# A change to a kernel

A Trainium2 kernel in raw Bass. Each change is traced through the code before it is run; then its result is given, and at the end why.

## The inputs

From the reference program:

~~~python
D_MODEL = 2048
BATCH = 1
SEQ = 256
DEPTH = 1
ATTN_HEAD_DIM = 128
ATTN_HEADS = D_MODEL // ATTN_HEAD_DIM
ATTN_WIDTH = ATTN_HEADS * ATTN_HEAD_DIM
MOBA_BLOCK = 256
MOBA_TOPK = 3
QUERY_CHUNK = 32
SSM_EXPAND = 2
SSM_INNER = SSM_EXPAND * D_MODEL
SSM_HEAD_DIM = 64
SSM_HEADS = SSM_INNER // SSM_HEAD_DIM
SSM_GROUPS = 8
SSM_STATE = 128
SSM_CONV = 4
SSM_CHUNK = 128
SSM_CONV_DIM = SSM_INNER + 2 * SSM_GROUPS * SSM_STATE
N_BRANCHES = 2
D_FF = 4 * D_MODEL
IN_SPLITS = (ATTN_WIDTH, ATTN_WIDTH, ATTN_WIDTH, SSM_INNER, SSM_CONV_DIM, SSM_HEADS, N_BRANCHES * D_MODEL)
IN_COLS = 3 * ATTN_WIDTH + SSM_INNER + SSM_CONV_DIM + SSM_HEADS + N_BRANCHES * D_MODEL
EPS = 1e-6
NEG_INF = -1e30
kernel_name = "hybrid_moba_ssd_gated_block"
_drawn_inputs = setup_inputs
def setup_inputs(seed: int = 0) -> dict:
    key = jax.random.key(seed)
    ks = jax.random.split(key, 18)
    f32 = jnp.float32
    def normal(k, shape, scale):
        return jax.random.normal(k, shape, f32) * scale
    x = normal(ks[0], (BATCH, SEQ, D_MODEL), 1.0)
    mix_norm_w = 1.0 + normal(ks[1], (DEPTH, D_MODEL), 0.02)
    w_in = normal(ks[2], (DEPTH, D_MODEL, IN_COLS), D_MODEL ** -0.5)
    q_norm_w = 1.0 + normal(ks[3], (DEPTH, ATTN_HEAD_DIM), 0.02)
    k_norm_w = 1.0 + normal(ks[4], (DEPTH, ATTN_HEAD_DIM), 0.02)
    conv_w = normal(ks[5], (DEPTH, SSM_CONV, SSM_CONV_DIM), SSM_CONV ** -0.5)
    conv_b = normal(ks[6], (DEPTH, SSM_CONV_DIM), 0.01)
    dt0 = jnp.exp(jax.random.uniform(ks[7], (DEPTH, SSM_HEADS), f32, math.log(1e-3), math.log(1e-1)))
    dt_bias = dt0 + jnp.log(-jnp.expm1(-dt0))
    a_log = jnp.log(jax.random.uniform(ks[8], (DEPTH, SSM_HEADS), f32, 1.0, 16.0))
    d_skip = 1.0 + normal(ks[9], (DEPTH, SSM_HEADS), 0.02)
    ssm_norm_w = 1.0 + normal(ks[10], (DEPTH, SSM_INNER), 0.02)
    w_attn_out = normal(ks[11], (DEPTH, ATTN_WIDTH, D_MODEL), ATTN_WIDTH ** -0.5)
    w_ssm_out = normal(ks[12], (DEPTH, SSM_INNER, D_MODEL), SSM_INNER ** -0.5)
    w_out = normal(ks[13], (DEPTH, D_MODEL, D_MODEL), D_MODEL ** -0.5)
    mlp_norm_w = 1.0 + normal(ks[14], (DEPTH, D_MODEL), 0.02)
    w_up = normal(ks[15], (DEPTH, D_MODEL, D_FF), D_MODEL ** -0.5)
    w_down = normal(ks[16], (DEPTH, D_FF, D_MODEL), D_FF ** -0.5)
    return {"x": x, "mix_norm_w": mix_norm_w, "w_in": w_in, "q_norm_w": q_norm_w, "k_norm_w": k_norm_w,
            "conv_w": conv_w, "conv_b": conv_b, "dt_bias": dt_bias, "a_log": a_log, "d_skip": d_skip,
            "ssm_norm_w": ssm_norm_w, "w_attn_out": w_attn_out, "w_ssm_out": w_ssm_out, "w_out": w_out,
            "mlp_norm_w": mlp_norm_w, "w_up": w_up, "w_down": w_down}
def setup_inputs(seed=0):
    import zlib
    import numpy as np
    out = dict(_drawn_inputs(seed))
    spreads = {}
    factors = {'mix_norm_w': 3.267,
     'q_norm_w': 8.0,
     'k_norm_w': 8.0,
     'conv_b': 7.886,
     'd_skip': 200.0,
     'ssm_norm_w': 16.128,
     'mlp_norm_w': 10.126}
    for name, (base, spread) in spreads.items():
        noise = np.random.default_rng([zlib.crc32(name.encode()), seed]).standard_normal(out[name].shape)
        drawn = base * np.exp(spread * noise) if base else spread * noise
        out[name] = __import__('jax').numpy.asarray(drawn.astype(out[name].dtype))
    for name, factor in factors.items():
        out[name] = (out[name] * factor).astype(out[name].dtype)
    return out
~~~

## The kernel

This version passes the check below. Parts that the changes do not touch are left out, as marked.

~~~python
import concourse.bass as bass
from concourse import mybir
from contextlib import ExitStack
D = 2048
T = 256
P = 128
NTOK = T // P
HD = 128
NH = D // HD
INNER = 2 * D
SHD = 64
SNH = INNER // SHD
GROUPS = 8
HG = SNH // GROUPS
GW = INNER // GROUPS
NST = 128
# ... lines 17 to 22 left out
COLS = 512
KT = D // P
UK = 2
# ... lines 26 to 30 left out
B_CONV = 12
# ... lines 32 to 36 left out
def build(nc, x, mix_norm_w, w_in, q_norm_w, k_norm_w, conv_w, conv_b, dt_bias, a_log, d_skip, ssm_norm_w,
# ... lines 38 to 47 left out
    with ctx:
        BASE = 16512
        KB = 1024
        at = {"RAW": 0, "HI": 16 * KB, "LO": 32 * KB, "A": 48 * KB, "B": 80 * KB, "C": 112 * KB, "D": 144 * KB,
              "E": 164 * KB, "W": 180 * KB}
        def sb(name, region, off, shape, dt=f32):
            return nc.alloc_sbuf_tensor_at(name, shape, dt, offset=BASE + at[region] + off)
# ... lines 55 to 57 left out
        xT_hi = sb("xT_hi", "A", 0, [P, KT, T], f32r)
        xT_lo = sb("xT_lo", "A", 16 * KB, [P, KT, T], f32r)
        gT_hi = sb("gT_hi", "A", 0, [P, KT, T], f32r)
        gT_lo = sb("gT_lo", "A", 16 * KB, [P, KT, T], f32r)
        aT_hi = sb("aT_hi", "B", 0, [P, KT, T], f32r)
        aT_lo = sb("aT_lo", "B", 16 * KB, [P, KT, T], f32r)
        sT_lo = sb("sT_lo", "B", 0, [P, 2 * KT, T], f32r)
        hT_hi = sb("hT_hi", "B", 0, [P, KT, T], f32r)
        hT_lo = sb("hT_lo", "B", 16 * KB, [P, KT, T], f32r)
        q_st = sb("q_st", "C", 0, [P, NTOK, COLS])
        k_st = sb("k_st", "C", 4 * KB, [P, NTOK, COLS])
        v_st = sb("v_st", "C", 8 * KB, [P, NTOK, COLS])
        sq = sb("sq", "C", 12 * KB, [P, 8, HD])
        qT = sb("qT", "C", 16 * KB, [P, 4, T])
        kT = sb("kT", "C", 20 * KB, [P, 4, T])
        prob = sb("prob", "C", 24 * KB, [P, 3 * P])
        probT = sb("probT", "C", 24 * KB + 1536, [P, 3 * P])
        dist = sb("dist", "C", 24 * KB + 3072, [P, 3 * P])
        dist_i = sb("dist_i", "C", 24 * KB + 4608, [P, 3 * P], i32)
        xs = sb("xs", "C", 0, [P, GROUPS, NTOK, GW])
        sT_hi = sb("sT_hi", "C", 0, [P, 2 * KT, T], f32r)
        fT_hi = sb("fT_hi", "C", 0, [P, KT, T], f32r)
        fT_lo = sb("fT_lo", "C", 16 * KB, [P, KT, T], f32r)
        dtw = sb("dtw", "D", 0, [P, KT, SNH])
        dtw_hl = sb("dtw_hl", "D", 4 * KB, [P, KT, 2 * SNH], f32r)
# ... lines 83 to 89 stand in the diff
        cacc = sb("cacc", "E", 8 * KB, [P, 4, T])
        cT = sb("cT", "E", 12 * KB, [P, 4, T])
        merged = sb("merged", "E", 0, [P, NTOK, D])
        h = sb("h", "E", 0, [P, NTOK, D])
        tla_hi = sb("tla_hi", "W", 0, [P, HG, P], f32r)
        tla_lo = sb("tla_lo", "W", 8 * KB, [P, HG, P], f32r)
        M = sb("M", "W", 0, [P, HG, P])
# ... lines 97 to 107 stand in the diff
        y_st = [sb(f"y_st{i}", "W", 4 * KB * i, [P, NTOK, GW]) for i in range(2)]
        s_half = sb("s_half", "W", 0, [P, NTOK, COLS])
        m_st = sb("m_st", "W", 8 * KB, [P, NTOK, COLS])
        r_st = sb("r_st", "W", 0, [P, NTOK, COLS])
        woff = [21 * KB]
        def small(name, shape, dt=f32):
# ... lines 114 to 116 left out
            t = sb(name, "W", woff[0], shape, dt)
# ... lines 118 to 152 left out
        dts = [sb(f"dts{i}", "C", 12 * KB + 512 * i, [P, NTOK, SNH]) for i in range(8)]
        xjunk = [sb(f"xjunk{t}", "B", 8 * KB * t, [P, D]) for t in range(NTOK)]
        X_BANK = [6, 7, 4, 5, 2, 3, 6, 7]
        ps = [ctx.enter_context(nc.psum_tensor(f"ps{i}", [P, 512], f32)) for i in range(8)]
        SETS = [(ps[0], ps[1]), (ps[2], ps[3]), (ps[4], ps[5])]
        def sem(name):
            return ctx.enter_context(nc.semaphore(name))
# ... lines 160 to 218 left out
        c_back = sem("c_back")
        c_out = sem("c_out")
        g_copied = sem("g_copied")
        tla_ready = sem("tla_ready")
        xf_ready = sem("xf_ready")
        skip_ready = sem("skip_ready")
        seg_mm = sem("seg_mm")
        cb_mm = sem("cb_mm")
# ... lines 227 to 234 stand in the diff
        yo_done = sem("yo_done")
        y_done = sem("y_done")
        z_sig = sem("z_sig")
        yz_done = sem("yz_done")
        ysq_done = sem("ysq_done")
# ... lines 240 to 274 left out
        def later(n):
            return not (isinstance(n, int) and n == 0)
        block = ctx.enter_context(nc.Block())
        @block.sync
        def _(sp):
# ... lines 280 to 292 left out
            def load_block(b, w, row0, col0, then=None):
                for s in range(US):
                    if not (isinstance(b, int) and b == 0 and s < SLOTS):
                        sp.wait_ge(lo_ready, US * b + s - SLOTS + 1)
                    src = w[bass.ds(row0 + s * UK * P, UK * P), bass.ds(col0, COLS)]
# ... lines 298 to 340 left out
        def _(pe):
            mm = nc.tensor.matmul
            def transpose(dst, src):
                return nc.tensor.transpose(dst, src, ident[:, :])
            def stream(b, k, uses, hi, lo, kt0=0, ready=None, after=None):
# ... lines 346 to 383 left out
                def f():
                    pe.wait_ge(normed, 2 * n + 2)
                    if later(n):
                        pe.wait_ge(probT_ready, n)
                    transpose(ps[7][:, P:2 * P], prob[:, 0:P])
                    transpose(ps[7][:, 2 * P:3 * P], prob[:, P:2 * P])
                    transpose(ps[7][:, 0:P], prob[:, 2 * P:3 * P]).then_inc(p_T, 1)
# ... lines 391 to 412 left out
            def at_scores(n, hh):
                def f():
                    if later(n):
                        pe.wait_ge(aT_lo_done, n)
                    mm(ps[6][:, 0:T], qT[:, hh, P:T], kT[:, hh, :], start=True, stop=True)
                    mm(ps[6][:, T:T + P], qT[:, hh, 0:P], kT[:, hh, 0:P], start=True, stop=True).then_inc(scores, 1)
# ... lines 419 to 453 left out
            def decay_matmuls():
                pe.wait_ge(dt_ready, 1)
                mm(ps[6][:, 0:SNH], strict[:, :], la[:, 0, :], start=True, stop=True)
                mm(ps[6][:, SNH:2 * SNH], tri[:, :], la[:, 1, :], start=True, stop=True).then_inc(dec_mm, 1)
# ... lines 458 to 460 left out
            stream(B_QKV, 0, 0, xT_hi, xT_lo, ready=lambda s: pe.wait_ge(xT_lo_done, 2 * s + 2), after=a)
            stream(B_QKV + 1, 1, 0, xT_hi, xT_lo, after={0: [dt_matmuls], 1: [dt_transposes]})
            pe.wait_ge(par_ready, 1)
            stream(B_QKV + 2, 2, 0, xT_hi, xT_lo, after={1: [decay_matmuls], 4: [qk_transposes(0)]})
            pe.wait_ge(dec_exp, 1)
            def qkv_group(g):
# ... lines 467 to 469 left out
                stream(B_QKV + 3 * g, 0, g, xT_hi, xT_lo, after=a[0])
                pe.wait_ge(qkT_ready, 2 * g)
                stream(B_QKV + 3 * g + 1, 1, g, xT_hi, xT_lo, after=a[1])
                stream(B_QKV + 3 * g + 2, 2, g, xT_hi, xT_lo, after=a[2])
            qkv_group(1)
            with pe.Fori(2, 4) as g:
                qkv_group(g)
            def conv_T(m, i, staged, backs):
                def f():
# ... lines 479 to 485 stand in the diff
                        for t in range(NTOK):
                            o = (c % 2) * T + t * P
# ... lines 488 to 534 stand in the diff
                    last.then_inc(y_mm, 1)
                return f
            def ssd_after(n, c, g):
                def seg():
# ... lines 539 to 545 stand in the diff
                        dst = ps[4 + i][:, :]
                        for k, part in enumerate((tla_hi, tla_lo)):
                            last = mm(dst, strict_r[:, :], part[:, 4 * i:4 * i + 4, :].rearrange("p h l -> p (h l)"),
# ... lines 549 to 561 stand in the diff
                stream(b + 1, 1, 10 + 2 * j, xT_hi, xT_lo, after=ssd_after(4 * j + 1, 1, 2 * j))
                stream(b + 2, 0, 11 + 2 * j, xT_hi, xT_lo, after=ssd_after(4 * j + 2, 0, 2 * j + 1))
                stream(b + 3, 1, 11 + 2 * j, aT_hi, aT_lo, after=ssd_after(4 * j + 3, 1, 2 * j + 1))
            ssd_blocks(0)
            with pe.Fori(1, 4) as j:
                ssd_blocks(j)
            def y_transposes(G, i):
                def f():
                    pe.wait_ge(y_copied, G + 1)
                    for c in range(4):
                        for t in range(NTOK):
                            o = (c % 2) * T + t * P
                            last = transpose(ps[4 + 2 * i + c // 2][:, o:o + P], y_st[i][:, t, c * P:(c + 1) * P])
                    last.then_inc(y_T, 1)
                return f
            with pe.Fori(0, 2) as i:
                for k in range(2):
                    jb = 2 * i + k
                    G = 2 * jb
                    stream(B_GATE + jb, k, 18 + i, xT_hi, xT_lo,
                           after={2: [y_transposes(G, 0)], 6: [y_transposes(G + 1, 1)]})
            def m_transposes(j):
                def f():
                    pe.wait_ge(m_ready, j + 1)
                    if later(j):
# ... lines 587 to 593 left out
            stream(B_SSM, 0, 20, sT_hi, sT_lo, ready=lambda s: pe.wait_ge(sT_lo_done, 2 * s + 2))
            stream(B_SSM + 1, 1, 20, sT_hi, sT_lo, kt0=KT, ready=lambda s: pe.wait_ge(sT_lo_done, KT + 2 * s + 2))
# ... lines 596 to 642 left out
            def mlp(q):
                b = B_MLP + 8 * q
                for u in range(4):
                    if later(q) or u:
                        stream(b + u, u % 2, 26 + 4 * q + u // 2, hT_hi, hT_lo,
                               after={3: [r_transposes(q, u - 1)]} if u else None)
# ... lines 649 to 662 left out
        def _(act):
            A = nc.scalar.activation
            def split(b, s):
# ... lines 666 to 670 left out
                A(whi[s % SLOTS][:, :, :], raw[s % SLOTS][:, :, :], ACT.Copy).then_inc(hi_ready, 1)
            def steps(b, work=None, last=False):
                for s in range(US):
                    if not (last and s + LEAD >= US):
                        split(b, s + LEAD)
                    for f in (work or {}).get(s, ()):
                        f()
# ... lines 678 to 684 left out
            A(strict_r[:, :], strict[:, :], ACT.Copy).then_inc(strict_ready, 1)
            act.wait_ge(mix_T, 1)
            A(par[:, 0:KT], ps[0][:, 0:KT], ACT.Copy).then_inc(mix_ready, 1)
            act.wait_ge(mix_ready, 1)
            def x_hi(i):
                def f():
                    act.wait_ge(x_T, i + 1)
                    for kk in range(2):
                        kt = 2 * i + kk
                        A(xT_hi[:, kt, :], ps[X_BANK[i]][:, kk * T:(kk + 1) * T], ACT.Copy,
                          scale=par[:, MIX_C + kt:MIX_C + kt + 1]).then_inc(xT_hi_done, 1)
# ... lines 696 to 703 left out
            def dtw_round():
                act.wait_ge(dtw_loaded, 16)
                A(dtw_hl[:, :, 0:SNH], dtw[:, :, :], ACT.Copy).then_inc(dtw_hi_done, 1)
            def par_copy():
# ... lines 708 to 710 left out
                A(par[:, CW_C + 96:NPAR], ps[4][:, 256:352], ACT.Copy).then_inc(par_ready, 1)
            def evac_qk(g, i, st):
                def f():
# ... lines 714 to 719 left out
                    A(st[:, 1, :], SETS[i][1][:, :], ACT.Copy, scale=rstd1[:, 1:2]).then_inc(set_free[i], 1)
                return f
            def evac_v(g):
                def f():
                    block_done(B_QKV + 3 * g + 2)
                    if later(g):
                        act.wait_ge(pv, 4 * g)
                    A(v_st[:, 0, :], SETS[2][0][:, :], ACT.Copy, scale=rstd1[:, 0:1])
                    A(v_st[:, 1, :], SETS[2][1][:, :], ACT.Copy, scale=rstd1[:, 1:2]).then_inc(set_free[2], 1)
# ... lines 729 to 741 left out
                def f():
                    act.wait_ge(maxed, 2 * n + 2)
                    if later(n):
                        act.wait_ge(normed, 2 * n)
                    A(prob[:, 0:T], prob[:, 0:T], ACT.Exp, bias=negmax[:, 0:1], accum_out=psum_[:, 0:1])
                    A(prob[:, T:T + P], prob[:, T:T + P], ACT.Exp, bias=negmax[:, 1:2],
                      accum_out=psum_[:, 1:2]).then_inc(expd, 1)
                return f
            def at_copy(n):
                def f():
                    act.wait_ge(p_T, n + 1)
                    if later(n):
                        act.wait_ge(pv, n)
                    A(probT[:, :], ps[7][:, 0:3 * P], ACT.Copy).then_inc(probT_ready, 1)
                return f
            def at_hi(n):
                def f():
                    act.wait_ge(pv, n + 1)
                    A(aT_hi[:, bass.ds(n, 1), :].rearrange("p a t -> p (a t)"), ps[6][:, 0:T], ACT.Copy) \
                        .then_inc(aT_hi_done, 1)
# ... lines 762 to 771 left out
            def dt_chain():
# ... lines 773 to 785 left out
                A(la_hi[:, :, :], la[:, :, :], ACT.Copy).then_inc(la_hi_ready, 1)
            def dtT_copy():
                act.wait_ge(dt_mm, 1)
                A(dtT[:, :], ps[6][:, 0:T], ACT.Copy).then_inc(dtT_ready, 1)
# ... lines 790 to 793 left out
            def add(d, step, f):
                d.setdefault(step, []).append(f)
                return d
# ... lines 797 to 802 left out
            def qkv_group(g):
# ... lines 804 to 807 left out
                steps(B_QKV + 3 * g + 2, add(a[2], 7, evac_v(g)))
# ... lines 809 to 811 left out
            def conv_evac(m, k, i):
                def f():
                    block_done(B_CONV + m)
                    if not (isinstance(m, int) and m < 2):
                        act.wait_ge(c_T, m - 1)
                    A(c_st[i][:, 0, :], SETS[k][0][:, :], ACT.Copy, scale=rstd1[:, 0:1])
                    A(c_st[i][:, 1, :], SETS[k][1][:, :], ACT.Copy, scale=rstd1[:, 1:2]).then_inc(set_free[k], 1)
                return f
            def conv_first(m):
                def f():
                    act.wait_ge(c_T, m + 1)
                    act.wait_ge(c_par, m + 1)
                    if later(m):
# ... lines 825 to 828 left out
                        if c % 2:
                            i.then_inc(c_first, 1)
                return f
            def conv_silu(m, dst):
                def f():
# ... lines 834 to 859 stand in the diff
            a = attention(12)
            steps(B_CONV, add(a[0], 7, conv_evac(0, 0, 0)))
            steps(B_CONV + 1, conv_work(0, BT[:, 0:4, :], "B", conv_evac(1, 1, 1), a[1]))
            steps(B_CONV + 2, conv_work(1, BT[:, 4:8, :], "B", conv_evac(2, 0, 0), a[2]))
            steps(B_CONV + 3, conv_work(2, CT[:, 0:4, :], "C", conv_evac(3, 1, 1)))
            steps(B_CONV + 4, conv_work(3, CT[:, 4:8, :], "C", conv_evac(4, 0, 0)))
            with act.Fori(0, 3) as i:
                steps(B_CONV + 5 + 2 * i, conv_work(4 + 2 * i, cT[:, :, :], "x", conv_evac(5 + 2 * i, 1, 1)))
                steps(B_CONV + 6 + 2 * i, conv_work(5 + 2 * i, cT[:, :, :], "x", conv_evac(6 + 2 * i, 0, 0)))
            steps(B_CONV + 11, conv_work(10, cT[:, :, :], "x", conv_evac(11, 1, 1)))
            def ssd_exp(n):
                def f():
                    for i in range(2):
# ... lines 873 to 885 stand in the diff
                    if later(g):
                        act.wait_ge(yz_done, g)
                        act.wait_ge(ysq_done, 2 * g)
                    for t in range(NTOK):
                        A(zs[:, t, :], SETS[0][t][:, :], ACT.Sigmoid, scale=rstd1[:, t:t + 1]).then_inc(z_sig, 1)
                return f
            def agate(b, j):
                def f():
                    block_done(b)
                    for t in range(NTOK):
                        i = A(merged[:, t, bass.ds(j * COLS, COLS)], SETS[1][t][:, :], ACT.Sigmoid,
                              scale=rstd1[:, t:t + 1])
                    i.then_inc(set_free[1], 1)
                return f
            def y_squares(g):
                def f():
                    act.wait_ge(yz_done, g + 1)
                    if later(g):
                        act.wait_ge(yrs_done, g)
                    for t in range(NTOK):
                        A(zs[:, t, :], xs[:, bass.ds(g, 1), t, :].rearrange("p a n -> p (a n)"), ACT.Square,
                          accum_out=gss[:, t:t + 1]).then_inc(ysq_done, 1)
                return f
            def ssd_blocks(j):
                b = B_SSD + 4 * j
# ... lines 911 to 922 stand in the diff
                ssd_blocks(j)
            def sgate_evac(b, k, j):
                def f():
                    block_done(b)
                    for t in range(NTOK):
                        i = A(sgate[:, t, bass.ds(j * COLS, COLS)], SETS[k][t][:, :], ACT.Sigmoid,
                              scale=rstd1[:, t:t + 1])
                    i.then_inc(set_free[k], 1)
                return f
            def s_hi(G, i):
                def f():
                    act.wait_ge(y_T, G + 1)
                    for c in range(4):
                        A(sT_hi[:, bass.ds(4 * G + c, 1), :].rearrange("p a t -> p (a t)"),
                          ps[4 + 2 * i + c // 2][:, (c % 2) * T:(c % 2 + 1) * T], ACT.Copy,
                          scale=sw[i][:, c:c + 1]).then_inc(sT_hi_done, 1)
# ... lines 939 to 945 left out
                def f():
                    block_done(B_SSM + 2 * j)
                    if later(j):
                        act.wait_ge(m_step, 3 * j)
                    for t in range(NTOK):
                        i = A(s_half[:, t, :], SETS[0][t][:, :], ACT.Copy)
                    i.then_inc(set_free[0], 1)
                return f
            def g_hi(j):
                def f():
                    act.wait_ge(m_T, j + 1)
                    for i in range(2):
                        A(gT_hi[:, bass.ds(4 * j + 2 * i, 2), :], heads(ps[4 + i][:, :], 2), ACT.Copy) \
                            .then_inc(gT_hi_done, 1)
# ... lines 960 to 969 left out
                def f():
                    act.wait_ge(set_free[j % 2], 25 + j // 2)
                    act.wait_ge(h_sq, 2 * j)
                    for t in range(NTOK):
                        A(zs[:, t, :], h[:, t, j * COLS:(j + 1) * COLS], ACT.Square,
                          accum_out=hss[:, t, j:j + 1]).then_inc(h_sq, 1)
                return f
            def h_hi(j):
                def f():
                    act.wait_ge(h_T, j + 1)
                    ba = 6 if j % 2 == 0 else 4
                    for c in range(4):
                        kt = 4 * j + c
                        A(hT_hi[:, kt, :], ps[ba + c // 2][:, (c % 2) * T:(c % 2 + 1) * T], ACT.Copy,
                          scale=par[:, MLP_C + kt:MLP_C + kt + 1]).then_inc(hT_hi_done, 1)
# ... lines 985 to 999 left out
            def f_hi(n, u):
                def f():
                    act.wait_ge(r_T, n + 1)
                    for i in range(2):
                        A(fT_hi[:, 4 * u + 2 * i:4 * u + 2 * i + 2, :], heads(ps[4 + 2 * (u % 2) + i][:, :], 2),
                          ACT.Copy).then_inc(fT_hi_done, 1)
# ... lines 1006 to 1023 left out
        def _(dve):
# ... lines 1025 to 1031 left out
            def steps(b, work=None, last=False):
                for s in range(US):
                    if not (last and s + LEAD >= US):
                        split(b, s + LEAD)
                    for f in (work or {}).get(s, ()):
                        f()
# ... lines 1038 to 1057 left out
            def x_mean():
                dve.wait_ge(xsq_done, 2)
                V.tensor_scalar(xss[:, :], xss[:, :], 1.0 / D, EPS, ALU.mult, ALU.add).then_inc(xms_done, 1)
# ... lines 1061 to 1103 left out
            def qk_sums(g, i):
                def f():
# ... lines 1106 to 1109 left out
                    V.tensor_reduce(ssum[:, :], sq[:, :, :], AX.X, ALU.add).then_inc(qk_sum, 1)
                    dve.wait_ge(qk_sum, n + 1)
                    V.tensor_scalar(ssum[:, :], ssum[:, :], 1.0 / HD, EPS, ALU.mult, ALU.add).then_inc(qk_ms, 1)
                return f
            def qk_norm(g, i, st):
                def f():
                    n = 2 * g + i
                    dve.wait_ge(qk_rstd, n + 1)
                    v = st[:, :, :].rearrange("p t (h d) -> p (t h) d", d=HD)
                    V.tensor_tensor(v, v, over(rqk[:, :], 2, HD), ALU.mult).then_inc(qk_normed, 1)
                return f
            def at_bias(n, hh):
                def f():
                    dve.wait_ge(scores, n + 1)
                    if hh == 0:
                        dve.wait_ge(slope_done, (n // 4 if isinstance(n, int) else slope_group[0]) + 1)
                    if later(n):
                        dve.wait_ge(p_T, n)
                    V.scalar_tensor_tensor(prob[:, :], dist[:, :], negslope[:, hh:hh + 1], ps[6][:, 0:3 * P],
                                           ALU.mult, ALU.add).then_inc(biased, 1)
# ... lines 1130 to 1148 left out
                def f():
                    dve.wait_ge(aT_hi_done, n + 1)
                    V.tensor_tensor(aT_lo[:, bass.ds(n, 1), :].rearrange("p a t -> p (a t)"), ps[6][:, 0:T],
                                    fp(aT_hi[:, bass.ds(n, 1), :].rearrange("p a t -> p (a t)")),
                                    ALU.subtract).then_inc(aT_lo_done, 1)
# ... lines 1154 to 1164 left out
            def add(d, step, f):
                d.setdefault(step, []).append(f)
                return d
# ... lines 1168 to 1183 left out
            def conv_taps(m, half, tap):
                def f():
# ... lines 1186 to 1188 left out
                    for tp in ([0], [1, 2])[tap]:
                        for cc in range(2):
# ... lines 1191 to 1194 left out
                            V.scalar_tensor_tensor(cacc[:, c, sh:T], ps[4 + half][:, cc * T:cc * T + T - sh],
                                                   cw[:, 2 - tp, c:c + 1], cacc[:, c, sh:T], ALU.mult,
                                                   ALU.add).then_inc(c_tap, 1)
                return f
            def conv_work(m, more=None):
                d = dict(more or {})
                add(d, 1, conv_taps(m, 0, 0))
                add(d, 2, conv_taps(m, 0, 1))
                add(d, 3, conv_taps(m, 1, 0))
                add(d, 3, conv_taps(m, 1, 1))
                return d
            a = attention(12, 3)
            steps(B_CONV, a[0])
            steps(B_CONV + 1, conv_work(0, a[1]))
            steps(B_CONV + 2, conv_work(1, a[2]))
            steps(B_CONV + 3, conv_work(2))
            steps(B_CONV + 4, conv_work(3))
            with dve.Fori(0, 3) as i:
                steps(B_CONV + 5 + 2 * i, conv_work(4 + 2 * i))
                steps(B_CONV + 6 + 2 * i, conv_work(5 + 2 * i))
# ... lines 1215 to 1224 stand in the diff
                    dve.wait_ge(cbm_done, n + 1)
                    dve.wait_ge(dec_done, 2 * n + 2)
                    V.tensor_tensor(M[:, :, :], M[:, :, :], over(cbm[:, :], 1, HG), ALU.mult) \
                        .then_inc(M_ready, 1)
                return f
            def ssd_y(n, c, g):
                def f():
                    dve.wait_ge(y_mm, n + 1)
                    dve.wait_ge(skip_ready, n + 1)
                    V.tensor_tensor(xs_at(g, c), xs_at(g, c), ps[6][:, :], ALU.add).then_inc(yd_done, 1)
                    if c == 1:
                        dve.wait_ge(off_mm, g + 1)
                        V.tensor_tensor(yoff[:, :, :], heads(ps[7][:, :], HG),
                                        over(eac[:, bass.ds(g * HG, HG)], 2, SHD), ALU.mult).then_inc(yo_done, 1)
                        dve.wait_ge(yo_done, g + 1)
                        dve.wait_ge(yd_done, n + 1)
                        V.tensor_tensor(xs_at(g, c), xs_at(g, c), yoff[:, :, :].rearrange("p h d -> p (h d)"),
                                        ALU.add).then_inc(y_done, 1)
                return f
            def z_gate(g):
                def f():
                    for t in range(NTOK):
                        dve.wait_ge(z_sig, 2 * g + 2)
                        i = V.scalar_tensor_tensor(zs[:, t, :], SETS[0][t][:, :], rstd1[:, t:t + 1], zs[:, t, :],
                                                   ALU.mult, ALU.mult)
                    i.then_inc(set_free[0], 1)
                return f
            def y_gated(g, k):
                def f():
                    dve.wait_ge(y_done, g + 1)
                    dve.wait_ge(set_free[0], 11 + g)
                    v = xs[:, bass.ds(g, 1), :, :].rearrange("p a t n -> p (a t) n")
                    V.tensor_tensor(v, v, zs[:, :, :], ALU.mult).then_inc(yz_done, 1)
                return f
            def y_norm(g):
                def f():
                    dve.wait_ge(ysq_done, 2 * g + 2)
                    if later(g):
                        dve.wait_ge(yrs_done, g)
                    V.tensor_scalar(gss[:, :], gss[:, :], 1.0 / GW, EPS, ALU.mult, ALU.add).then_inc(yms_done, 1)
# ... lines 1265 to 1269 left out
            def merge_attn(b, j):
                def f():
                    block_done(b)
                    dve.wait_ge(set_free[1], 11 + 2 * j)
                    for t in range(NTOK):
                        v = merged[:, t, bass.ds(j * COLS, COLS)]
                        i = V.tensor_tensor(v, v, SETS[1][t][:, :], ALU.mult)
                    i.then_inc(set_free[1], 1)
                return f
            def ssd_blocks(j):
                b = B_SSD + 4 * j
# ... lines 1281 to 1296 stand in the diff
                ssd_blocks(j)
            def s_lo(G, i):
                def f():
                    for half in range(2):
                        dve.wait_ge(sT_hi_done, 4 * G + 2 * half + 2)
                        for cc in range(2):
                            c = 2 * half + cc
                            V.scalar_tensor_tensor(
                                sT_lo[:, bass.ds(4 * G + c, 1), :].rearrange("p a t -> p (a t)"),
                                ps[4 + 2 * i + half][:, cc * T:(cc + 1) * T], sw[i][:, c:c + 1],
                                fp(sT_hi[:, bass.ds(4 * G + c, 1), :].rearrange("p a t -> p (a t)")),
# ... lines 1308 to 1311 left out
            def merge_ssm(j):
                def f():
                    block_done(B_SSM + 2 * j + 1)
                    dve.wait_ge(set_free[0], 21 + j)
                    if later(j):
                        dve.wait_ge(m_T, j)
                    for t in range(NTOK):
                        V.tensor_tensor(m_st[:, t, :], SETS[1][t][:, :], s_half[:, t, :], ALU.add) \
# ... lines 1320 to 1326 left out
                def f():
                    for i in range(2):
                        dve.wait_ge(gT_hi_done, 2 * j + i + 1)
                        V.tensor_tensor(gT_lo[:, bass.ds(4 * j + 2 * i, 2), :], heads(ps[4 + i][:, :], 2),
                                        fp(gT_hi[:, bass.ds(4 * j + 2 * i, 2), :]), ALU.subtract) \
                            .then_inc(gT_lo_done, 1)
# ... lines 1333 to 1361 left out
            def h_mean():
                dve.wait_ge(h_sq, 8)
                V.tensor_reduce(hs2[:, :], hss[:, :, :], AX.X, ALU.add).then_inc(hsum_done, 1)
                dve.wait_ge(hsum_done, 1)
                V.tensor_scalar(hs2[:, :], hs2[:, :], 1.0 / D, EPS, ALU.mult, ALU.add).then_inc(hms_done, 1)
# ... lines 1367 to 1400 left out
        def _(pool):
            G = nc.gpsimd
# ... lines 1403 to 1428 left out
            def qk_work(g, i, st):
# ... lines 1430 to 1436 left out
                if later(n):
# ... lines 1438 to 1445 left out
            def conv_par(m, cb_):
                if later(m):
                    pool.wait_ge(c_tap, 12 * m)
                G.tensor_copy(cb[:, :], par[:, bass.ds(CB_C + 4 * cb_, 4)])
                for k in range(4):
                    i = G.tensor_copy(cw[:, k, :], par[:, bass.ds(CW_C + 48 * k + 4 * cb_, 4)])
# ... lines 1452 to 1455 left out
                conv_par(4 + m, m)
            def ssd(n, c, g):
                if later(n):
                    pool.wait_ge(y_mm, n)
# ... lines 1460 to 1467 stand in the diff
                G.tensor_tensor(tla_lo[:, :, :], over(tri[:, :], 1, HG),
                                over(fp(la_lo[:, c, bass.ds(g * HG, HG)]), 2, P),
                                ALU.mult).then_inc(tla_ready, 1)
                if c == 0:
                    G.tensor_tensor(xd[:, :, :], xg, over(dtd[:, bass.ds(g * HG, HG)], 2, SHD), ALU.mult)
                G.tensor_tensor(xf[:, :, :], xg, over(dt_[:, c, bass.ds(g * HG, HG)], 2, SHD), ALU.mult) \
                    .then_inc(xf_ready, 1)
                G.tensor_tensor(xg, xg, over(dskip[:, bass.ds(g * HG, HG)], 2, SHD), ALU.mult) \
                    .then_inc(skip_ready, 1)
            def y_rstd(g):
                pool.wait_ge(yms_done, g + 1)
# ... lines 1479 to 1485 stand in the diff
            def ssd_groups(j):
                ssd(4 * j, 0, 2 * j)
                if later(j):
                    y_rstd(2 * j - 1)
                ssd(4 * j + 1, 1, 2 * j)
                ssd(4 * j + 2, 0, 2 * j + 1)
# ... lines 1492 to 1498 stand in the diff
            def y_copy(Gn, i):
                pool.wait_ge(yfin, 2 * Gn + 2)
                G.tensor_copy(y_st[i][:, :, :], xs[:, bass.ds(Gn, 1), :, :].rearrange("p a t n -> p (a t) n"))
                G.tensor_copy(sw[i][:, :], par[:, bass.ds(SSM_C + 4 * Gn, 4)]).then_inc(y_copied, 1)
# ... lines 1503 to 1510 left out
            with pool.Fori(0, 4) as j:
                pool.wait_ge(m_step, 3 * j + 3)
                G.tensor_tensor(m_st[:, :, :], m_st[:, :, :], merged[:, :, bass.ds(j * COLS, COLS)], ALU.add) \
# ... lines 1514 to 1536 left out
~~~

## The check

Each version is built for the chip and then run in the instruction-level simulator with its race detector on. The run must end, and the outputs must be finite and agree with the reference within bounds. A version can fail by a data race, a semaphore race, a deadlock, NaN or inf, wrong values, a read of memory that it has not written, or a refusal by the build. The simulator fills memory that was never written with NaN and refuses most reads of bytes that still belong to an earlier tile.

## Change 1, to the kernel above

~~~diff
--- before.py
+++ after.py
@@ -83,7 +83,6 @@
         prow = sb("prow", "D", 12 * KB, [P, 4, P])
         BT = sb("BT", "D", 0, [P, GROUPS, T])
         CT = sb("CT", "D", 8 * KB, [P, GROUPS, T])
-        Btok = sb("Btok", "D", 16 * KB, [P, GROUPS * NST])
         sgate = sb("sgate", "D", 0, [P, NTOK, D])
         x_in = sb("x_in", "E", 0, [P, NTOK, D])
         c_st = [sb(f"c_st{i}", "E", 4 * KB * i, [P, NTOK, COLS]) for i in range(2)]
@@ -97,11 +96,10 @@
         zs = sb("zs", "W", 4 * KB, [P, NTOK, COLS])
         xf = sb("xf", "W", 12 * KB, [P, HG, SHD])
         xd = sb("xd", "W", 14 * KB, [P, HG, SHD])
-        prev = sb("prev", "W", 14 * KB, [P, GW])
         yoff = sb("yoff", "W", 16 * KB, [P, HG, SHD])
         BTg = sb("BTg", "W", 18 * KB, [P, T])
         CTg = sb("CTg", "W", 19 * KB, [P, T])
-        Btg = sb("Btg", "W", 20 * KB, [P, NST])
+        cb01 = sb("cb01", "W", 20 * KB, [P, P])
         cbm = sb("cbm", "W", 20 * KB + 512, [P, P])
         dtT = sb("dtT", "W", 0, [P, T])
         la = sb("la", "W", 1 * KB, [P, NTOK, SNH])
@@ -227,8 +225,7 @@
         dec_done = sem("dec_done")
         cbm_done = sem("cbm_done")
         M_ready = sem("M_ready")
-        st_mm = sem("st_mm")
-        prev_ready = sem("prev_ready")
+        cb01_ready = sem("cb01_ready")
         off_mm = sem("off_mm")
         y_mm = sem("y_mm")
         yd_done = sem("yd_done")
@@ -479,7 +476,8 @@
                     pe.wait_ge(set_free[i], staged)
                     if later(m):
                         pe.wait_ge(c_silu, m)
-                        pe.wait_ge(c_out, backs)
+                        if later(backs):
+                            pe.wait_ge(c_out, backs)
                     else:
                         pe.wait_ge(set_free[2], 4)
                     for c in range(4):
@@ -488,47 +486,47 @@
                             last = transpose(ps[4 + c // 2][:, o:o + P], c_st[i][:, t, c * P:(c + 1) * P])
                     last.then_inc(c_T, 1)
                 return f
-            def conv_back(m, src, chunks):
+            def conv_back(m, src):
                 def f():
                     pe.wait_ge(c_silu, m + 1)
-                    for t in range(chunks):
+                    for t in range(NTOK):
                         for c in range(4):
                             last = transpose(ps[4 + t][:, c * P:(c + 1) * P], src[:, c, t * P:(t + 1) * P])
                     last.then_inc(c_back, 1)
                 return f
             a = attention(3)
-            def conv_after(m, i, staged, backs, src=None, chunks=2, more=None):
+            def conv_after(m, i, staged, backs, src=None, more=None):
                 d = dict(more or {})
                 d[1] = d.get(1, []) + [conv_T(m, i, staged, backs)]
                 if src is not None:
-                    d[6] = d.get(6, []) + [conv_back(m, src, chunks)]
+                    d[6] = d.get(6, []) + [conv_back(m, src)]
                 return d
             pe.wait_ge(qkT_ready, 7)
             stream(B_CONV, 0, 4, xT_hi, xT_lo, after=a[0])
             pe.wait_ge(qkT_ready, 8)
-            stream(B_CONV + 1, 1, 4, xT_hi, xT_lo, after=conv_after(0, 0, 5, 0, BT[:, 0:4, :], 1, a[1]))
-            stream(B_CONV + 2, 0, 5, xT_hi, xT_lo, after=conv_after(1, 1, 5, 1, BT[:, 4:8, :], 1, a[2]))
-            stream(B_CONV + 3, 1, 5, xT_hi, xT_lo, after=conv_after(2, 0, 6, 2))
-            stream(B_CONV + 4, 0, 6, xT_hi, xT_lo, after=conv_after(3, 1, 6, 2))
+            stream(B_CONV + 1, 1, 4, xT_hi, xT_lo, after=conv_after(0, 0, 5, 0, more=a[1]))
+            stream(B_CONV + 2, 0, 5, xT_hi, xT_lo, after=conv_after(1, 1, 5, 0, more=a[2]))
+            stream(B_CONV + 3, 1, 5, xT_hi, xT_lo, after=conv_after(2, 0, 6, 0))
+            stream(B_CONV + 4, 0, 6, xT_hi, xT_lo, after=conv_after(3, 1, 6, 0))
             with pe.Fori(0, 3) as i:
-                stream(B_CONV + 5 + 2 * i, 1, 6 + i, xT_hi, xT_lo, after=conv_after(4 + 2 * i, 0, 7 + i, 2 + 2 * i, cT))
-                stream(B_CONV + 6 + 2 * i, 0, 7 + i, xT_hi, xT_lo, after=conv_after(5 + 2 * i, 1, 7 + i, 3 + 2 * i, cT))
-            stream(B_CONV + 11, 1, 9, xT_hi, xT_lo, after=conv_after(10, 0, 10, 8, cT))
-            def ssd_state(n, c, g):
-                def f():
+                stream(B_CONV + 5 + 2 * i, 1, 6 + i, xT_hi, xT_lo, after=conv_after(4 + 2 * i, 0, 7 + i, 2 * i, cT))
+                stream(B_CONV + 6 + 2 * i, 0, 7 + i, xT_hi, xT_lo, after=conv_after(5 + 2 * i, 1, 7 + i, 1 + 2 * i, cT))
+            stream(B_CONV + 11, 1, 9, xT_hi, xT_lo, after=conv_after(10, 0, 10, 6, cT))
+            def ssd_off(n, g):
+                def f():
+                    pe.wait_ge(xf_ready, n)
+                    pe.wait_ge(cb01_ready, g + 1)
+                    if later(g):
+                        pe.wait_ge(yo_done, g)
+                    mm(ps[7][:, :], cb01[:, :], xd[:, :, :].rearrange("p h d -> p (h d)"), start=True,
+                       stop=True).then_inc(off_mm, 1)
+                return f
+            def ssd_y(n, c, g):
+                def f():
+                    pe.wait_ge(M_ready, n + 1)
                     pe.wait_ge(xf_ready, n + 1)
                     if c == 0:
-                        if later(g):
-                            pe.wait_ge(yo_done, g)
-                        mm(ps[7][:, :], Btg[:, :], xd[:, :, :].rearrange("p h d -> p (h d)"), start=True,
-                           stop=True).then_inc(st_mm, 1)
-                    else:
-                        pe.wait_ge(prev_ready, g + 1)
-                        mm(ps[7][:, :], CTg[:, P:T], prev[:, :], start=True, stop=True).then_inc(off_mm, 1)
-                return f
-            def ssd_y(n, c, g):
-                def f():
-                    pe.wait_ge(M_ready, n + 1)
+                        pe.wait_ge(cb01_ready, g + 1)
                     for hh in range(HG):
                         last = mm(ps[6][:, hh * SHD:(hh + 1) * SHD], M[:, hh, :], xf[:, hh, :], start=True,
                                   stop=True)
@@ -539,7 +537,7 @@
                     pe.wait_ge(g_copied, g + 1)
                     if later(n):
                         pe.wait_ge(yd_done, n)
-                    mm(ps[6][:, 0:P], BTg[:, c * P:(c + 1) * P], CTg[:, c * P:(c + 1) * P], start=True,
+                    mm(ps[6][:, 0:T - c * P], BTg[:, c * P:(c + 1) * P], CTg[:, c * P:T], start=True,
                        stop=True).then_inc(cb_mm, 1)
                     pe.wait_ge(tla_ready, n + 1)
                     for i in range(2):
@@ -549,13 +547,13 @@
                                       start=(k == 0), stop=(k == 1))
                         last.then_inc(seg_mm, 1)
                 if later(n):
-                    return {1: [seg], 2: [ssd_state(n, c, g)], 4: [ssd_y(n, c, g)]}
+                    return {1: [seg], 2: [ssd_off(n, g)] if c else [], 4: [ssd_y(n, c, g)]}
                 def banks_free():
-                    pe.wait_ge(c_out, 10)
+                    pe.wait_ge(c_out, 8)
                     pe.wait_ge(aT_lo_done, NH)
                     pe.wait_ge(strict_ready, 1)
-                return {0: [conv_T(11, 1, 10, 9)], 3: [conv_back(11, cT, 2)], 5: [banks_free, seg],
-                        6: [ssd_state(n, c, g)], 7: [ssd_y(n, c, g)]}
+                return {0: [conv_T(11, 1, 10, 7)], 3: [conv_back(11, cT)], 5: [banks_free, seg],
+                        7: [ssd_y(n, c, g)]}
             def ssd_blocks(j):
                 b = B_SSD + 4 * j
                 stream(b, 0, 10 + 2 * j, xT_hi, xT_lo, after=ssd_after(4 * j, 0, 2 * j))
@@ -834,26 +832,20 @@
                     act.wait_ge(c_tap, 12 * m + 12)
                     A(dst, cacc[:, :, :], ACT.Silu).then_inc(c_silu, 1)
                 return f
-            def conv_out(m, kind):
-                def f():
-                    if kind != "C":
-                        act.wait_ge(c_back, back_count(m))
-                    if kind == "B":
-                        A(Btok[:, m * COLS:(m + 1) * COLS], ps[4][:, :], ACT.Copy).then_inc(c_out, 1)
-                    if kind == "x":
-                        g = m - 4
-                        A(xs[:, bass.ds(g, 1), 0, :].rearrange("p a n -> p (a n)"), ps[4][:, :], ACT.Copy)
-                        A(xs[:, bass.ds(g, 1), 1, :].rearrange("p a n -> p (a n)"), ps[5][:, :], ACT.Copy) \
-                            .then_inc(c_out, 1)
-                return f
-            def back_count(m):
-                return m + 1 if isinstance(m, int) and m < 2 else m - 1
+            def conv_out(m):
+                def f():
+                    g = m - 4
+                    act.wait_ge(c_back, g + 1)
+                    A(xs[:, bass.ds(g, 1), 0, :].rearrange("p a n -> p (a n)"), ps[4][:, :], ACT.Copy)
+                    A(xs[:, bass.ds(g, 1), 1, :].rearrange("p a n -> p (a n)"), ps[5][:, :], ACT.Copy) \
+                        .then_inc(c_out, 1)
+                return f
             def conv_work(m, dst, kind, evac_f, more=None):
                 d = dict(more or {})
                 add(d, 1, conv_first(m))
                 add(d, 4, conv_silu(m, dst))
-                if kind != "C":
-                    add(d, 6, conv_out(m, kind))
+                if kind == "x":
+                    add(d, 6, conv_out(m))
                 if evac_f:
                     add(d, 7, evac_f)
                 return d
@@ -873,13 +865,6 @@
                         act.wait_ge(seg_mm, 2 * n + i + 1)
                         A(M[:, 4 * i:4 * i + 4, :], heads(ps[4 + i][:, :], 4), ACT.Exp).then_inc(dec_done, 1)
                 return f
-            def ssd_prev(g):
-                def f():
-                    act.wait_ge(st_mm, g + 1)
-                    if later(g):
-                        act.wait_ge(off_mm, g)
-                    A(prev[:, :], ps[7][:, :], ACT.Copy).then_inc(prev_ready, 1)
-                return f
             def z_sigmoid(b, g):
                 def f():
                     block_done(b)
@@ -911,12 +896,12 @@
                 n = 4 * j
                 g = 2 * j
                 if later(j):
-                    steps(b, {2: [ssd_exp(n)], 3: [ssd_prev(g)], 7: [z_sigmoid(b, g)]})
+                    steps(b, {2: [ssd_exp(n)], 7: [z_sigmoid(b, g)]})
                 else:
-                    steps(b, {1: [conv_first(11)], 3: [conv_silu(11, cT[:, :, :])], 4: [conv_out(11, "x")],
-                              6: [ssd_exp(n)], 7: [ssd_prev(g), z_sigmoid(b, g)]})
+                    steps(b, {1: [conv_first(11)], 3: [conv_silu(11, cT[:, :, :])], 4: [conv_out(11)],
+                              6: [ssd_exp(n)], 7: [z_sigmoid(b, g)]})
                 steps(b + 1, {2: [ssd_exp(n + 1)], 6: [y_squares(g)], 7: [agate(b + 1, j)]})
-                steps(b + 2, {2: [ssd_exp(n + 2)], 3: [ssd_prev(g + 1)], 7: [z_sigmoid(b + 2, g + 1)]})
+                steps(b + 2, {2: [ssd_exp(n + 2)], 7: [z_sigmoid(b + 2, g + 1)]})
                 steps(b + 3, {2: [ssd_exp(n + 3)], 6: [y_squares(g + 1)]})
             ssd_blocks(0)
             with act.Fori(1, 4) as j:
@@ -1215,10 +1200,14 @@
             steps(B_CONV + 11, conv_work(10))
             def xs_at(g, t):
                 return xs[:, bass.ds(g, 1), t, :].rearrange("p a n -> p (a n)")
-            def ssd_cbm(n):
+            def ssd_cbm(n, c, g):
                 def f():
                     dve.wait_ge(cb_mm, n + 1)
                     V.tensor_tensor(cbm[:, :], ps[6][:, 0:P], tri[:, :], ALU.mult).then_inc(cbm_done, 1)
+                    if c == 0:
+                        if later(g):
+                            dve.wait_ge(off_mm, g)
+                        V.tensor_copy(cb01[:, :], ps[6][:, P:T]).then_inc(cb01_ready, 1)
                 return f
             def ssd_M(n):
                 def f():
@@ -1281,16 +1270,16 @@
                 n = 4 * j
                 g = 2 * j
                 if later(j):
-                    steps(b, {1: [ssd_cbm(n)], 3: [ssd_M(n)], 5: [ssd_y(n, 0, g)], 7: [z_gate(g)]})
+                    steps(b, {1: [ssd_cbm(n, 0, g)], 3: [ssd_M(n)], 5: [ssd_y(n, 0, g)], 7: [z_gate(g)]})
                 else:
                     steps(b, {1: [conv_taps(11, 0, 0), conv_taps(11, 0, 1)],
                               2: [conv_taps(11, 1, 0), conv_taps(11, 1, 1)],
-                              6: [ssd_cbm(n)], 7: [ssd_M(n), z_gate(g), ssd_y(n, 0, g)]})
-                steps(b + 1, {1: [ssd_cbm(n + 1)], 3: [ssd_M(n + 1)], 5: [ssd_y(n + 1, 1, g)],
+                              6: [ssd_cbm(n, 0, g)], 7: [ssd_M(n), z_gate(g), ssd_y(n, 0, g)]})
+                steps(b + 1, {1: [ssd_cbm(n + 1, 1, g)], 3: [ssd_M(n + 1)], 5: [ssd_y(n + 1, 1, g)],
                               6: [y_gated(g, 0)], 7: [y_norm(g)]})
-                steps(b + 2, {1: [ssd_cbm(n + 2)], 3: [ssd_M(n + 2)], 5: [ssd_y(n + 2, 0, g + 1)],
+                steps(b + 2, {1: [ssd_cbm(n + 2, 0, g + 1)], 3: [ssd_M(n + 2)], 5: [ssd_y(n + 2, 0, g + 1)],
                               7: [z_gate(g + 1)]})
-                steps(b + 3, {1: [ssd_cbm(n + 3)], 3: [ssd_M(n + 3)], 5: [ssd_y(n + 3, 1, g + 1)],
+                steps(b + 3, {1: [ssd_cbm(n + 3, 1, g + 1)], 3: [ssd_M(n + 3)], 5: [ssd_y(n + 3, 1, g + 1)],
                               6: [y_gated(g + 1, 1)], 7: [y_norm(g + 1), merge_attn(b + 3, j)]})
             ssd_blocks(0)
             with dve.Fori(1, 4) as j:
@@ -1460,8 +1449,8 @@
                 xg = heads(xs[:, bass.ds(g, 1), c, :].rearrange("p a n -> p (a n)"), HG)
                 if c == 0:
                     G.tensor_copy(BTg[:, :], BT[:, bass.ds(g, 1), :].rearrange("p a t -> p (a t)"))
-                    G.tensor_copy(CTg[:, :], CT[:, bass.ds(g, 1), :].rearrange("p a t -> p (a t)"))
-                    G.tensor_copy(Btg[:, :], Btok[:, bass.ds(g * NST, NST)]).then_inc(g_copied, 1)
+                    G.tensor_copy(CTg[:, :], CT[:, bass.ds(g, 1), :].rearrange("p a t -> p (a t)")) \
+                        .then_inc(g_copied, 1)
                 G.tensor_tensor(tla_hi[:, :, :], over(tri[:, :], 1, HG),
                                 over(fp(la_hi[:, c, bass.ds(g * HG, HG)]), 2, P),
                                 ALU.mult)
@@ -1479,7 +1468,7 @@
                 if later(g):
                     pool.wait_ge(yfin, 2 * g)
                 G.tensor_tensor(grs[:, :], gss[:, :], neghalf[:, 0:2], ALU.pow).then_inc(yrs_done, 1)
-            pool.wait_ge(c_out, 3)
+            pool.wait_ge(c_out, 1)
             pool.wait_ge(c_silu, 5)
             pool.wait_ge(dt_ready, 2)
             pool.wait_ge(la_lo_ready, 1)
@@ -1492,7 +1481,7 @@
                 y_rstd(2 * j)
                 ssd(4 * j + 3, 1, 2 * j + 1)
             ssd_groups(0)
-            pool.wait_ge(c_out, 10)
+            pool.wait_ge(c_out, 8)
             with pool.Fori(1, 4) as j:
                 ssd_groups(j)
             y_rstd(7)
~~~

### Trace

1. Hunks, in order.
 - `Btok` (D+16 KB), `prev` (W+14 KB) and `Btg` (W+20 KB) go. `cb01`, [P, P] fp32, takes W+20 KB.
 - `st_mm` and `prev_ready` go; `cb01_ready` is new.
 - PE `conv_T`: the `c_out` wait stands behind `later(backs)`.
 - PE `conv_back` loses `chunks`, the four B/C blocks lose their back transposes, and the `backs` constants drop by two.
 - PE `ssd_state` becomes `ssd_off` (ps[7], only c = 1). `ssd_y` gains waits. The CB matmul widens to `ps[6][:, 0:T - c * P]`. `banks_free` waits 8.
 - ACT: `conv_out` serves only x; `ssd_prev` goes.
 - DVE: `ssd_cbm` also copies `ps[6][:, P:T]` to `cb01`.
 - Pool: the `Btg` copy goes, `g_copied` moves to the `CTg` copy, and the `c_out` waits become 1 and 8.

2. Space. `cb01` is 128 × 4 = 512 bytes, from W+20480 to W+20992, and `cbm` starts at 20 KB + 512 = 20992. They touch without overlap. `woff` starts at 21 KB, past `cbm`. These are exactly the bytes `Btg` held.

3. Algebra. Is the new product the old one? Formerly ps[7] held Btg.T @ xd, copied to `prev`, then C1.T @ prev. Now `ps[6][:, P:T]` = BTg[:, 0:P].T @ CTg[:, P:T], with chunk-0 source tokens on partitions and chunk-1 tokens on columns. As the stationary operand, `cb01` gives cb01.T @ xd: for chunk-1 token l, the sum over s of (B_s·C_l) xd_s. That is the old product reassociated. `xd` carries `dtd` and DVE still multiplies by `eac`. No triangle mask belongs here, since all chunk-0 tokens precede chunk 1, and the copy applies none. Shapes: K = 128, M = 128, N = 8 × 64 = 512, one bank. All operands are fp32.

4. CB matmul width. c = 0: N = 256, CTg[:, 0:256]. c = 1: N = 128, CTg[:, 128:256] against BTg[:, 128:256]. Columns 0:P hold the within-chunk product in both cases, so `cbm` is unchanged. One matmul with start set writes the bank alone, so no open accumulation group has its bits cleared.

5. `c_out` numbering. Only m = 4..11 increment, so x group g = m - 4 makes it g + 1. `conv_T(m)` overwrites ps[4] and ps[5], so it needs the evacuation of m - 1, count m - 4. Loop i = 0: `conv_T(4)` waits 2i = 0 and `conv_T(5)` waits 1. i = 1: `conv_T(6)` 2, `conv_T(7)` 3. i = 2: `conv_T(8)` 4, `conv_T(9)` 5. Then `conv_T(10)` 6 and `conv_T(11)` 7. All agree. At i = 0 the symbolic 2*i is not an int, so a wait for 0 is emitted; it is met at once.

6. m = 1..3 and 4 with no `c_out` wait. Could transposes overwrite ps[4]/ps[5] still being read? Those banks are read by `conv_first` (ACT) and the taps (DVE). `pe.wait_ge(c_silu, m)` follows `act.wait_ge(c_tap, 12 * m + 12)` for m - 1, and `conv_first(m-1)` stands earlier on ACT's strict FIFO queue. No back transpose runs for these blocks, so no third reader exists.

7. `c_back`. PE increments for m = 4..11, giving 1..8; ACT waits `g + 1` = m - 3. m = 4 waits 1, m = 7 waits 4, m = 11 waits 8. `cT` is rewritten by silu(m) only after ACT passed `conv_out(m-1)` and its `c_back` wait, so PE's read of it is over.

8. Call sites. The first four use `conv_after(0, 0, 5, 0, more=a[1])` and its like, so src stays None; the loop calls pass `cT` as the fifth positional argument. `{2: [ssd_off(n, g)] if c else []}` yields an empty list for c = 0. The body of `stream` that consumes it is left out; a plain iteration over an empty list does nothing.

9. Pool's start. `c_out` ≥ 1 covers x group 0. `c_silu` ≥ 5 covers BT (silu 0, 1) and CT (2, 3). `ssd_groups(0)` also processes g = 1, whose xs needs c_out 2: is it ordered? `ssd(2)` first waits `y_mm` 2, PE issues those after `banks_free`, and that waits `c_out` 8, the last evacuation. Ordered. Nothing reads `Btok` now in the printed lines.

10. `xf`/`xd` to PE. `ssd_off(1)` waits `xf_ready` 1, incremented by `ssd(0)` on an instruction issued after the `xd` multiply. Each Q7 core handles its instructions in turn, and completion needs all eight, so `xd` is written. `ssd_y` has its own `pe.wait_ge(xf_ready, n + 1)`, replacing the one lost with `ssd_state`.

11. `xd` now lives longer, until the c = 1 block. Can Pool overwrite it early? `ssd(1)` has c = 1 and leaves `xd` alone. `ssd(2)` writes it after `pool.wait_ge(y_mm, n)`, n = 2. `y_mm` 2 comes from `ssd_y(1)` at step 4 of the block, after `ssd_off(1)` at step 2, and matmuls complete in program order. Middle trip j = 2: `ssd(10)` waits `y_mm` 10, behind `ssd_off(9)`. Last: `ssd(14)` waits 14, behind `ssd_off(13)`. `prev`, which shared these bytes, no longer writes there.

12. `cb01` handshakes. Write: DVE after `cb_mm` n + 1. First read: `ssd_off(1)` waits `cb01_ready` 1. Rewrite for g = 1 waits `off_mm` 1; for g = 7 waits 7. Each is one increment per group from one engine. The first DVE write comes behind `cb_mm`, hence behind `g_copied` and Pool's initial waits, where `Btg` was formerly written.

13. ps[6] after the copy. PE's `ssd_y` for c = 0 overwrites all 512 columns. The copy follows `cbm_done`, but DVE issues it before the M multiply that increments `M_ready`, so `M_ready` covers it. `if c == 0: pe.wait_ge(cb01_ready, g + 1)` covers it directly as well. For c = 1 the sole reader is the `cbm` multiply, whose `cbm_done` precedes `M_ready`. The next CB matmul waits `yd_done` n.

14. ps[7]. The first write is `ssd_off(1)`, after `banks_free` with `aT_lo_done` 16 ended attention's use. g = 1 waits `yo_done` 1, the DVE read of the bank. The ACT read is gone. `y_transposes` later reach ps[7] via `y_copied` and `yfin`; the lines linking `yfin` are left out and unchanged.

15. Cycles? First block: PE step 5 issues CB and seg; ACT step 6 exponentiates; DVE step 6 does `cbm` and `cb01`, step 7 does M before `z_gate`; PE step 7 then runs `ssd_y(0)` and ends the block. Steady state: DVE's `off_mm` g wait refers to PE's previous block, step 2. PE's `ssd_off` waits refer to DVE's previous block. No wait points forward.

16. Order lost with `ssd_prev`. ACT's M writes still wait `seg_mm`, and `zs` still waits `yz_done` and `ysq_done`. PE needed `prev_ready` for `prev` and for ACT's read of ps[7], and both are gone. `g_copied` sits on the second Pool copy, behind the `BTg` copy on the same partitions and cores. `sgate` covers D+0 to 16 KB and never touched `Btok`.

17. Weighing. No fault appears. The riskiest new access is DVE's read of `ps[6][:, P:T]` against PE's overwrite, closed by the `cb01_ready` wait in `ssd_y`; next is the prolonged life of `xd`, closed by Pool's `y_mm` wait. Residual doubt lies in unseen lines that may use `c_out` or handle the empty list. The forecast is a pass.

Verdict before the run: it passes the check (chance of passing: 91 in 100).

### Result

The version passed the check. It also gave the right result on a Trainium2 chip.

## Why change 1 passed

A near version failed with a data race:

~~~text
PsumBankConflict: PSUM bank conflict (core 0): Activation READ(ps6) and the earlier DVE READ(ps6) both use PSUM bank 6, partitions 0-31, and nothing orders them: the earlier instruction is DVE instruction #521 and engine Activation is only synchronized with DVE instructions through #516.
Prior Instruction I-12806 : DVE TensorTensor wait:S[cb_mm]>=1 out=[dt.float32@cbm_107_set:[[128, 128], [1, 128]]] in=[dt.float32@ps6_set:[[512, 128], [1, 128]], dt.float32@tri_116_set:[[128, 128], [1, 128]]] op=AluOpType.mult  update:S[cbm_done]++1
[cut]
~~~

From that version to this one (the hunks that bear on the fault; one other is left out):

~~~diff
--- before.py
+++ after.py
@@ -866,11 +866,4 @@
                         A(M[:, 4 * i:4 * i + 4, :], heads(ps[4 + i][:, :], 4), ACT.Exp).then_inc(dec_done, 1)
                 return f
-            def ssd_cb01(n, g):
-                def f():
-                    act.wait_ge(cb_mm, n + 1)
-                    if later(g):
-                        act.wait_ge(off_mm, g)
-                    A(cb01[:, :], ps[6][:, P:T], ACT.Copy).then_inc(cb01_ready, 1)
-                return f
             def z_sigmoid(b, g):
                 def f():
@@ -904,10 +897,10 @@
                 g = 2 * j
                 if later(j):
-                    steps(b, {2: [ssd_exp(n), ssd_cb01(n, g)], 7: [z_sigmoid(b, g)]})
+                    steps(b, {2: [ssd_exp(n)], 7: [z_sigmoid(b, g)]})
                 else:
                     steps(b, {1: [conv_first(11)], 3: [conv_silu(11, cT[:, :, :])], 4: [conv_out(11)],
-                              6: [ssd_exp(n), ssd_cb01(n, g)], 7: [z_sigmoid(b, g)]})
+                              6: [ssd_exp(n)], 7: [z_sigmoid(b, g)]})
                 steps(b + 1, {2: [ssd_exp(n + 1)], 6: [y_squares(g)], 7: [agate(b + 1, j)]})
-                steps(b + 2, {2: [ssd_exp(n + 2), ssd_cb01(n + 2, g + 1)], 7: [z_sigmoid(b + 2, g + 1)]})
+                steps(b + 2, {2: [ssd_exp(n + 2)], 7: [z_sigmoid(b + 2, g + 1)]})
                 steps(b + 3, {2: [ssd_exp(n + 3)], 6: [y_squares(g + 1)]})
             ssd_blocks(0)
@@ -1208,8 +1201,12 @@
             def xs_at(g, t):
                 return xs[:, bass.ds(g, 1), t, :].rearrange("p a n -> p (a n)")
-            def ssd_cbm(n):
+            def ssd_cbm(n, c, g):
                 def f():
                     dve.wait_ge(cb_mm, n + 1)
                     V.tensor_tensor(cbm[:, :], ps[6][:, 0:P], tri[:, :], ALU.mult).then_inc(cbm_done, 1)
+                    if c == 0:
+                        if later(g):
+                            dve.wait_ge(off_mm, g)
+                        V.tensor_copy(cb01[:, :], ps[6][:, P:T]).then_inc(cb01_ready, 1)
                 return f
             def ssd_M(n):
~~~

The widened CB matmul puts two products in bank 6: `ps[6][:, 0:P]` for `cbm` and `ps[6][:, P:T]` for `cb01`. Both readers wait on the same `cb_mm`, so the place that could most easily have broken is their overlap.

In the passing version both reads stand in `ssd_cbm`: the multiply into `cbm`, then `V.tensor_copy(cb01[:, :], ps[6][:, P:T])`. Both are on VectorE, whose queue is strict FIFO, so no second engine reads the bank at that time.

In the near version the copy was `A(cb01[:, :], ps[6][:, P:T], ACT.Copy)` behind `act.wait_ge(cb_mm, n + 1)`. The message names exactly that pair: an Activation read of ps6 against the DVE TensorTensor writing `cbm`, with Activation synchronized only through DVE #516 while the multiply is #521.

Disjoint columns do not help. The deciding rule is in the message and in the Trainium skill's PSUM page: two engines may not access one bank and quadrant together, reads against reads included.

The other danger is PE's overwrite in `ssd_y`. `pe.wait_ge(cb01_ready, g + 1)` covers the copy, and `M_ready` covers the multiply, since `ssd_M` waits for `cbm_done`.

The trace in hindsight. The forecast was right. Step 13 decided it against PE's overwrite, but no step compared the two bank readers by engine, the near version's fault.

Step 1, "the four B/C blocks lose their back transposes": only the two B blocks had them. "The `backs` constants drop by two": m = 0 keeps 0 and m = 1 drops from 1 to 0. Step 6, "m = 1..3 and 4 with no `c_out` wait": m = 4 emits a wait for 0. Step 15, "PE's `ssd_off` waits refer to DVE's previous block": only `cb01_ready` does; `xf_ready` is Pool's and `yo_done` g comes two blocks earlier.

Step 8 and the end of step 14 rested on left-out lines; the pass settles the empty list and the `c_out` doubt for the checker.

To carry over. When a matmul is widened so that one PSUM bank serves two consumers released by the same semaphore, check that both reads are on one engine or ordered by a semaphore; disjoint columns and read-only access do not make them safe.
